# Two-layer decoder with four-branch gated attention, cross-attention and two feed-forward blocks

A Trainium2 kernel in raw Bass, and a series of changes to it. Each change is traced through the code, then its result is given.

The kernel runs `L = 2` layers on separate engine streams ordered by counting semaphores. Weights arrive as 222 units per layer through `RAW_SLOTS = 3` slots; ACT and DVE split each unit into a high and a low part in a ring of `WT_SLOTS = 6` slots, `AHEAD = 5` units before PE takes it. In `attend`, PE walks 32 gate units (the steps) and 8 branch units, and the gate steps also carry the scores, transposes and value products of `NSLOT = 21` attention slots, while DVE and ACT run the softmax between them through one score bank, one transpose bank and two halves of `pS` and `pT`. Finished head pairs leave PSUM banks 6 and 7 through `pair_hi` on ACT and `pair_lo` on DVE into four slots of `oTh` and `oTl`. Branch units multiply those slots by their weights, and DVE's `merge` combines the results with the `gates` tiles that ACT's `gate_tanh` wrote.

## The inputs

The reference program's inputs, by name, type and shape:

~~~text
x: float32 [1, 256, 1024]
mem: float32 [1, 256, 1024]
positions: int32 [1, 256]
ln_g: float32 [2, 4, 1024]
ln_b: float32 [2, 4, 1024]
ffn1_w_in: float32 [2, 1024, 5632]
ffn1_w_out: float32 [2, 2816, 1024]
ffn2_w_in: float32 [2, 1024, 5632]
ffn2_w_out: float32 [2, 2816, 1024]
w_in: float32 [2, 1024, 6704]
b_in: float32 [2, 6704]
w_branch: float32 [2, 4, 256, 1024]
w_o: float32 [2, 1024, 1024]
mla_q_norm: float32 [2, 256]
mla_w_uq: float32 [2, 256, 384]
mla_kv_norm: float32 [2, 128]
mla_w_ukv: float32 [2, 128, 512]
nsa_cmp_pos: float32 [2, 2, 32, 64]
nsa_cmp_w1: float32 [2, 2, 2048, 256]
nsa_cmp_w2: float32 [2, 2, 256, 64]
xa_w_q: float32 [2, 1024, 256]
xa_w_kv: float32 [2, 1024, 512]
xa_w_o: float32 [2, 256, 1024]
~~~

## The kernel

This version passes the check below. Parts that the changes do not touch are left out, as marked.

~~~python
from contextlib import ExitStack
import numpy as np
import concourse.bass as bass
from concourse import mybir
F32 = mybir.dt.float32
F32R = mybir.dt.float32r
I32 = mybir.dt.int32
ACT = mybir.ActivationFunctionType
ALU = mybir.AluOpType
AX = mybir.AxisListType
P = 128
D = 1024
S = 256
L = 2
FF = 2816
KT = D // P
TT = S // P
FT = FF // P
HD = 64
NH = 4
CMP = 15
CMPW = 16
WINDOW = 80
SCALE = HD ** -0.5
SCALE_D = 96 ** -0.5
ALPHA = (2 * L) ** 0.25
LN_EPS = 1e-5
RMS_EPS = 1e-6
NEG = -1e30
RAW_SLOTS = 3
WT_SLOTS = 6
AHEAD = WT_SLOTS - 1
A_Q, A_K, A_V, B_Q, B_KC, B_KS, B_VS, B_KW, B_VW, B_G = 0, 256, 512, 768, 1024, 1152, 1216, 1280, 1344, 1408
C_Q, C_K, C_V, C_F, D_CQ, D_CKV, D_KR, G_M = 1420, 1676, 1932, 2188, 2192, 2448, 2576, 2608
BRANCHES = (3, 2, 0, 1)
PROJ = [("col", D_CQ), ("col", D_CQ + 128), ("col", D_CKV), ("kr",), ("col", B_KC), ("pair", B_KS),
        ("col", B_Q), ("col", B_Q + 128), ("pair", B_VS),
        ("col", C_Q), ("col", C_Q + 128), ("col", C_K), ("col", C_K + 128), ("half", C_V, 0), ("half", C_V, 1),
        ("uq", 0), ("uq", 1), ("ukv",)] + [("w1", br, c) for br in range(2) for c in range(4)] + [
        ("col", A_Q), ("col", A_Q + 128), ("col", A_K), ("col", A_K + 128), ("half", A_V, 0), ("half", A_V, 1),
        ("w2", 0), ("w2", 1)]
MIXER = list(PROJ)
AFTER_GATE = {8: (0, 0), 10: (0, 1), 13: (1, 0), 16: (1, 1), 20: (2, 0), 24: (2, 1), 28: (3, 0), 31: (3, 1)}
for _s in range(4 * KT):
    MIXER += [("gate", *divmod(_s, KT))]
    if _s in AFTER_GATE:
        MIXER += [("branch", *AFTER_GATE[_s])]
MIXER += [("wo", _k) for _k in range(KT)]
MIXER += [("xk", 0), ("xk", 1), ("xv", 0), ("xv", 1), ("xq", 0), ("xq", 1), ("xo", 0), ("xo", 1)]
FFN_UNITS = 3 * FT
MIX0 = FFN_UNITS
FFN2_0 = MIX0 + len(MIXER)
UNITS = FFN2_0 + FFN_UNITS
assert UNITS % WT_SLOTS == 0 and UNITS % RAW_SLOTS == 0 and WT_SLOTS == 6 and RAW_SLOTS == 3
PA = ["dcq0", "dcq1", "dckv", "kc", "ks", "bq0", "bq1", "ssq", "cq0", "cq1", "ck0", "ck1", "kn0", "kn1",
      "aq0", "aq1", "ak0", "ak1", "cmp"] + [f"gate{b}_{n}" for b in range(4) for n in range(KT)]
PD = ["kr", "gf", "vs", "cv", "q0", "q1", "q2", "q3", "vd0", "vd1", "hid0", "decay", "hid1", "turn0",
      "turn1", "av"] + [f"y{b}_{n}" for b in range(4) for n in range(KT)]
MAIN_PA = {0: "dcq0", 1: "dcq1", 2: "dckv", 4: "kc", 5: "ks", 6: "bq0", 7: "bq1", 9: "cq0", 10: "cq1",
           11: "ck0", 12: "ck1", 26: "aq0", 27: "aq1", 28: "ak0", 29: "ak1"}
U_KR, U_VS, U_CV, U_UQ, U_UKV, U_W1, U_AV, U_W2 = (PROJ.index(u) for u in (
    ("kr",), ("pair", B_VS), ("half", C_V, 0), ("uq", 0), ("ukv",), ("w1", 0, 0), ("half", A_V, 0), ("w2", 0)))
NPROJ = len(PROJ)
U_WO = NPROJ + 40
U_X = U_WO + KT
ENDS_UNIT = {name: n for n, name in MAIN_PA.items()}
ENDS_UNIT |= {"kr": U_KR, "vs": U_VS, "cv": U_CV + 1, "q1": U_UQ, "q3": U_UQ + 1, "vd1": U_UKV,
              "hid0": U_W1 + 3, "hid1": U_W1 + 7, "av": U_AV + 1, "cmp": U_W2 + 1}
for _n, _u in enumerate(MIXER):
    if _u[0] == "gate":
        ENDS_UNIT[f"gate{_u[1]}_{_u[2]}"] = _n
    if _u[0] == "branch":
        ENDS_UNIT[f"y{_u[1]}_{4 * _u[2] + 3}"] = _n
PA_MID = [n for n in PA if n not in ENDS_UNIT]
PD_MID = [n for n in PD if n not in ENDS_UNIT]
HEADS = [(0, h, "d") for h in range(NH)] + [(1, h, "c") for h in range(NH)] + [(2, h, "a") for h in range(NH)]
CMP_SLOT = len(HEADS)
HEADS += [(3, 0, "cmp")] + [(3, h, kind) for h in range(NH) for kind in ("s", "w")]
NSLOT = len(HEADS)
PAIR_AT = {3: 0, 5: 1, 7: 2, 9: 3, 11: 4, 13: 5, 18: 6, 22: 7}
PAIR_END = {pair: step - 2 for step, pair in PAIR_AT.items()}
PAIRS = 8
BIAS = {"dcq0": 0, "dcq1": 1, "dckv": 2, "kr": 3, "kc": 4, "ks": 5, "bq0": 6, "bq1": 7, "cq0": 8, "cq1": 9,
        "ck0": 10, "ck1": 11, "aq0": 12, "aq1": 13, "ak0": 14, "ak1": 15}
NB = 48
GB0 = 16
LNG, LNB, POS, QN, KN, HALF = NB, NB + 32, NB + 64, NB + 96, NB + 98, NB + 99
NCOLS = HALF + 32
C_ID, C_CAUSAL, C_ALIBI, C_TRI = 0, 128, 384, 384 + 8 * 256
C_CMPB, C_CMPM = C_TRI + 256, C_TRI + 256 + 128
C_INV, C_OFF, C_PHASE, C_SEL = C_CMPM + 128, C_CMPM + 129, C_CMPM + 130, C_CMPM + 131
NCONST = C_SEL + 16
TWO_PI = 2 * np.pi
PI_1 = float(np.float32(6.28125))
PI_2 = 0.0019350051879882812
PI_3 = float(np.float32(TWO_PI - PI_1 - PI_2))
ROUND = float(1.5 * 2 ** 23)
# ... lines 98 to 131 left out
def build(nc, a, out):
    with ExitStack() as ctx:
        def sb(name, shape, dt=F32):
            return ctx.enter_context(nc.sbuf_tensor(name, shape, dt))
        def sem(name):
            return ctx.enter_context(nc.semaphore(name))
# ... lines 138 to 177 left out
        ps = ctx.enter_context(nc.psum_tensor("ps", [P, 8, 512], F32))
# ... lines 179 to 226 left out
        def col(i):
            return cur[:, i:i + 1]
        def k_rows(w):
            return w.rearrange("(kt p) n -> p kt n", p=P)
        def ffn_source(w_in, w_out, l, what, f):
            if what == "out":
                return w_out[l].rearrange("(f p) n -> f p n", p=P)[f]
            return k_rows(w_in[l]).rearrange("p kt (c f j) -> c f p kt j", c=2, f=FT)[0 if what == "g" else 1][f]
# ... lines 235 to 311 left out
        PLAIN = ("ffn",)
        def unit_at(j):
            return MIXER[j - MIX0] if MIX0 <= j < FFN2_0 else PLAIN
        def units_before(l, j, more=0):
            return l * UNITS + more * 6 + j
        def raw_fills(l, j, more=0):
            return l * (UNITS // RAW_SLOTS) + more * 2 + j // RAW_SLOTS + 1
        def at(l, per_layer, n):
            return l * per_layer + n
        def unit_done(l, j, more=0):
            return units_before(l, j, more) + 1 + WT_SLOTS
        def signal(name):
            return units_used if name in ENDS_UNIT else pa_ready if name in PA else pd_ready
        def ready(l, name):
            if name in ENDS_UNIT:
                return units_used, unit_done(l, MIX0 + ENDS_UNIT[name])
            own = PA_MID if name in PA else PD_MID
            return (pa_ready if name in PA else pd_ready), at(l, len(own), own.index(name) + 1)
        def free(l, name):
            own = PA if name in PA else PD
            return (pa_out if name in PA else pd_out), at(l, len(own), own.index(name) + 1)
        def evacuated(l, name):
            own = PA if name in PA else PD
            return (pa_out if name in PA else pd_out), at(l, len(own), own.index(name) + 3)
# ... lines 336 to 345 left out
                def bias_rows(r0, at_, n):
                    sp.dma_start(rows[l * NB + r0:l * NB + r0 + n, 0, :],
                                 b[at_:at_ + n * P].rearrange("(r c) -> r c", c=P)).then_inc(const_in, 16)
                def bias_part(r0, c0, at_, n):
                    sp.dma_start(rows[l * NB + r0:l * NB + r0 + 1, 0, c0:c0 + n],
                                 b[at_:at_ + n].unsqueeze(0)).then_inc(const_in, 16)
# ... lines 352 to 367 left out
            def load(src, dst, l, j, more=0):
                sp.wait_ge(lo_done, units_before(l, j, more) + 1)
                sp.dma_start(dst, src).then_inc(raw_in[j % RAW_SLOTS], 16)
# ... lines 371 to 401 left out
        N_CONST_DMAS = 4 + L * 15 + 5
# ... lines 403 to 414 left out
            def norm(l, s):
                pool.wait_ge(x_done, at(l, 4 * TT, TT * s + TT))
                pool.dma_start(gb[:, 0, :], a["ln_g"][l][s:s + 1, :].broadcast_to([P, D])).then_inc(gb_in, 16)
                pool.dma_start(gb[:, 1, :], a["ln_b"][l][s:s + 1, :].broadcast_to([P, D])).then_inc(gb_in, 16)
                for t in range(TT):
                    pool.wait_ge(stat_done, at(l, 4 * TT, TT * s + t + 1))
                    pool.tensor_tensor(rstd[:, t:t + 1], vare[:, t:t + 1], mhalf[:, :], ALU.pow).then_inc(rstd_done, 1)
                pool.wait_ge(tp_ready, at(l, 16, 8 + 4 * s + 4))
                pool.wait_ge(gb_in, at(l, 4 * 32, 32 * s + 32))
                for t in range(TT):
                    pool.tensor_tensor(xb[:, t, :], xb[:, t, :], gb[:, 0, :], ALU.mult).then_inc(x_mul, 1)
                    pool.wait_ge(x_mul, at(l, 4 * TT, TT * s + t + 1))
                    pool.tensor_tensor(xb[:, t, :], xb[:, t, :], gb[:, 1, :], ALU.add).then_inc(x_done, 1)
# ... lines 428 to 437 left out
        def tp_bank(q):
            return ps[:, 6 + q % 2, :].rearrange("p (k t n) -> p k t n", k=2, t=TT)
        def pa_tile(name):
            return ps[:, PA.index(name) % 2, :]
        def pd_tile(name):
            return ps[:, 2 + PD.index(name) % 2, :]
        S_BANK = ps[:, 4, :]
        PT_BANK = ps[:, 5, :]
        def o_bank(pair):
            return ps[:, 6 + pair % 2, 0:S]
        def value_tile(kind, h, t):
# ... lines 449 to 455 left out
        def _(pe):
            def mm3(o, lh, ll, rh, rl, first, last):
                pe.matmul(o, lh, rh, start=first, stop=False)
                pe.matmul(o, lh, rl, start=False, stop=False)
                return pe.matmul(o, ll, rh, start=False, stop=last)
# ... lines 461 to 468 left out
            def take(l, j, more=0):
                pe.wait_ge(lo_done, units_before(l, j, more) + RAW_SLOTS + 1)
                s_ = j % WT_SLOTS
                return wh[:, s_, :], wl[:, s_, :]
# ... lines 473 to 479 left out
            transpose_in(0, 1, xb)
            def feature_tile(o, h_, l_, l, ln=None):
                hv, lv = (w.rearrange("p (kt n) -> p kt n", kt=KT) for w in (h_, l_))
                for k in range(KT):
                    if ln is not None and k % 2 == 0:
                        pe.wait_ge(xT_ready, at(l, 16, 4 * ln + k // 2 + 1))
                    last = mm3(o, hv[:, k, :], lv[:, k, :], xTh[:, k, :], xTl[:, k, :], k == 0, k == KT - 1)
                return last
            def half_units(l, j, o, xh=xTh, xl=xTl):
                parts = [[w.rearrange("p (kt n) -> p kt n", kt=4) for w in take(l, j + i)] for i in range(2)]
                for t in range(TT):
# ... lines 491 to 496 left out
                return last
            def token_tile(o, h_, l_, n, xh=xTh, xl=xTl):
                hv, lv = (w[:, 0:KT * n].rearrange("p (kt n) -> p kt n", kt=KT) for w in (h_, l_))
                for t in range(TT):
# ... lines 501 to 504 left out
            def ffn(l, which, j0, ln):
                def hidden(f, j, more=0, ln_=None):
                    h_, l_ = take(l, j, more)
                    pe.wait_ge(gu_out, at(l, 2 * FT, FT * which + f + 1) + more * 2)
                    feature_tile(ps[:, 4 + f % 2, 0:S], h_, l_, l, ln_).then_inc(units_used, 1)
                    h_, l_ = take(l, j + 1, more)
                    feature_tile(ps[:, 4 + f % 2, S:2 * S], h_, l_, l).then_inc(units_used, 1)
                def down(f, j, more=0):
                    h_, l_ = take(l, j, more)
# ... lines 514 to 531 left out
            def scores(l, n):
                b, h, kind = HEADS[n]
                pe.wait_ge(s_out, at(l, NSLOT, n + 1))
                o = S_BANK
                if kind == "cmp":
                    for q in range(TT):
                        for hh in (0, 2):
                            i = (q * NH + hh) * CMPW
                            last = pe.matmul(o[:, i:i + 2 * CMPW], qB[:, hh // 2, P * q:P * q + P], kcmp[:, :],
                                             start=True, stop=True)
                    last.then_inc(s_ready, 1)
                    return
                for q in range(TT):
                    ob = o[:, 0:P] if q == 0 else o[:, P:3 * P]
                    nk = P * (q + 1)
                    if kind == "d":
                        last = pe.matmul(ob, qD[:, h, P * q:P * q + P], kD[:, h, 0:nk], start=True, stop=True)
                        continue
                    r = slice(64 * (h % 2), 64 * (h % 2) + 64)
                    qq = {"c": qC, "a": qA}.get(kind, qB)[r, h // 2, P * q:P * q + P]
                    if kind in "sw":
                        kk = kB[r, 0 if kind == "s" else 1, 0:nk]
                    else:
                        kk = (kC if kind == "c" else kA)[r, h // 2, 0:nk]
                    last = pe.matmul(ob, qq, kk, start=True, stop=(kind != "c"))
                    if kind == "c":
                        last = pe.matmul(ob, lq[:, h, P * q:P * q + P], rk[:, h, 0:nk], start=False, stop=True)
                last.then_inc(s_ready, 1)
            def turn(l, n):
                pe.wait_ge(p_ready, at(l, NSLOT, n + 1))
                pe.wait_ge(pt_out, at(l, NSLOT, n + 1))
                for i in range(2 if HEADS[n][2] == "cmp" else 3):
                    src = (pc[:, i, :, :].rearrange("p h c -> p (h c)") if HEADS[n][2] == "cmp"
                           else pS[:, n % 2, P * i:P * i + P])
                    last = pe.transpose(PT_BANK[:, P * i:P * i + P], src, ident)
                last.then_inc(pt_ready, 1)
            def cmp_values(h):
                r = slice(32 * h, 32 * h + CMPW)
                return pe.matmul(o_bank(6 + h // 2)[64 * (h % 2):64 * (h % 2) + 64, :], vcmp[r, :], pcT[r, :],
                                 start=True, stop=False)
            def values(l, n):
                b, h, kind = HEADS[n]
                pair = 2 * b + h // 2
                pe.wait_ge(pt_out, at(l, NSLOT, n + 2))
                if kind == "cmp":
                    pe.wait_ge(o_out, at(l, PAIRS, 6 + 1))
                    cmp_values(0)
                    cmp_values(1).then_inc(pv_done, 1)
                    return
                if kind == "s" and h == 2:
                    pe.wait_ge(o_out, at(l, PAIRS, 7 + 1))
                    cmp_values(2)
                    cmp_values(3)
                if kind in "dca" and h % 2 == 0:
                    pe.wait_ge(o_out, at(l, PAIRS, pair + 1))
                o = o_bank(pair)[64 * (h % 2):64 * (h % 2) + 64, :]
                pe.matmul(o, value_tile(kind, h, 0), pT[:, n % 2, 0:S], start=kind in "dca", stop=False)
                last = pe.matmul(o[:, P:S], value_tile(kind, h, 1), pT[:, n % 2, S:S + P], start=False,
                                 stop=kind != "s")
                last.then_inc(pv_done, 1)
            def project(l):
                for n in range(NPROJ):
                    if n in (U_CV, U_AV):
                        name = "cv" if n == U_CV else "av"
                        pe.wait_ge(*free(l, name))
                        half_units(l, MIX0 + n, pd_tile(name)).then_inc(signal(name), 1)
                        continue
                    if n in (U_CV + 1, U_AV + 1):
                        continue
                    h_, l_ = take(l, MIX0 + n)
                    if n in MAIN_PA:
                        name = MAIN_PA[n]
                        pe.wait_ge(*free(l, name))
                        feature_tile(pa_tile(name)[:, 0:S], h_, l_, l, 2 if n == 0 else None).then_inc(signal(name), 1)
                    elif n == U_KR:
                        pe.wait_ge(*free(l, "kr"))
                        feature_tile(pd_tile("kr")[:, 0:S], h_, l_, l).then_inc(signal("kr"), 1)
                    elif n == U_VS:
                        pe.wait_ge(*free(l, "vs"))
                        o = pd_tile("vs")[:, 0:S].rearrange("p (t n) -> p t n", t=TT)
                        token_tile(o, h_, l_, P).then_inc(signal("vs"), 1)
                    elif n in (U_UQ, U_UQ + 1):
                        if n == U_UQ:
                            pe.wait_ge(cqn_ready, at(l, 1, 1))
                        for h in range(2):
                            name = f"q{2 * (n - U_UQ) + h}"
                            pe.wait_ge(*free(l, name))
                            for k in range(2):
                                c0 = 256 * k + P * h
                                last = mm3(pd_tile(name)[:, 0:S], h_[:, c0:c0 + P], l_[:, c0:c0 + P],
                                           oTh[:, k, :], oTl[:, k, :], k == 0, k == 1)
                            last.then_inc(signal(name), 1)
                    elif n == U_UKV:
                        for i in range(2):
                            pe.wait_ge(*free(l, f"kn{i}"))
                            mm3(pa_tile(f"kn{i}")[:, 0:S], h_[:, P * i:P * i + P], l_[:, P * i:P * i + P],
                                oTh[:, 2, :], oTl[:, 2, :], True, True).then_inc(signal(f"kn{i}"), 1)
                        for t in range(TT):
                            pe.wait_ge(*free(l, f"vd{t}"))
                            mm3(pd_tile(f"vd{t}")[:, 0:S], oTh[:, 2, P * t:P * t + P], oTl[:, 2, P * t:P * t + P],
                                h_[:, 256:512], l_[:, 256:512], True, True).then_inc(signal(f"vd{t}"), 1)
                    elif U_W1 <= n < U_W1 + 8:
                        br, c = divmod(n - U_W1, 4)
# ... lines 635 to 645 left out
                    elif n == U_W2:
                        pe.wait_ge(hid_ready, at(l, 2, 1))
                        pe.wait_ge(*free(l, "cmp"))
                        wvh, wvl = (w[:, 0:256].rearrange("p (kt n) -> p kt n", kt=2) for w in (h_, l_))
                        for k in range(2):
# ... lines 651 to 653 left out
                    elif n == U_W2 + 1:
                        pe.wait_ge(hid_ready, at(l, 2, 2))
                        wvh, wvl = (w[:, 0:256].rearrange("p (kt n) -> p kt n", kt=2) for w in (h_, l_))
                        for k in range(2):
                            last = mm3(pa_tile("cmp")[:, 64:128], hvh[:, k, :, :].rearrange("p h c -> p (h c)"),
                                       hvl[:, k, :, :].rearrange("p h c -> p (h c)"),
                                       wvh[:, k, 0:HD], wvl[:, k, 0:HD], k == 0, k == 1)
                        last.then_inc(signal("cmp"), 1)
                    if n == 5:
                        pe.wait_ge(*evacuated(l, "kr"))
                        pe.wait_ge(*free(l, "gf"))
                        for t in range(TT):
                            last = pe.matmul(pd_tile("gf")[:, 16 * t:16 * t + 16], krt[64:80, P * t:P * t + P],
                                             ident[64:80, 64:80], start=True, stop=True)
                        last.then_inc(signal("gf"), 1)
                    if n in (U_W1 + 7, U_W1 + 11):
                        br = (n - U_W1 - 7) // 4
                        pe.wait_ge(gelu_done, at(l, 2, br + 1))
                        pe.wait_ge(*free(l, f"turn{br}"))
                        for k in range(2):
                            last = pe.matmul(pd_tile(f"turn{br}")[:, CMPW * k:CMPW * k + CMPW],
                                             hx[:, br, P * k:P * k + P], ident[0:CMPW, 0:CMPW], start=True, stop=True)
                        last.then_inc(signal(f"turn{br}"), 1)
                    if n == 7:
                        pe.wait_ge(sq_done, at(l, 1, 1))
                        pe.wait_ge(*free(l, "ssq"))
                        o = pa_tile("ssq")
                        for k in range(2):
                            pe.matmul(o[:, 0:S], ones[:, :], sq[:, k, :], start=(k == 0), stop=(k == 1))
                        pe.matmul(o[:, S:2 * S], ones[:, :], sq[:, 2, :], start=True, stop=True)\
                            .then_inc(signal("ssq"), 1)
                    if n == U_W1 + 3:
                        pe.wait_ge(ls_ready, at(l, 1, 1))
                        pe.wait_ge(*free(l, "decay"))
                        o = pd_tile("decay")[0:8, 0:S]
                        tri = const[:, C_TRI:C_TRI + S]
                        pe.matmul(o, ls8[:, 0, :], tri, start=True, stop=False)
                        pe.matmul(o[:, P:S], ls8[:, 1, :], tri[:, 0:P], start=False, stop=True)\
                            .then_inc(signal("decay"), 1)
            def attend(l):
                pe.wait_ge(kr_sum, at(l, 2, 2))
                step = 0
                for n in range(NPROJ, U_WO):
                    kind, b, i = MIXER[n]
                    h_, l_ = take(l, MIX0 + n)
                    if kind == "gate":
                        if step == 8:
                            pe.wait_ge(*evacuated(l, "cmp"))
                            pe.wait_ge(*evacuated(l, "av"))
                        if step < NSLOT:
                            scores(l, step)
                        name = f"gate{b}_{i}"
                        pe.wait_ge(*free(l, name))
                        hv, lv = (w.rearrange("p (kt n) -> p kt n", kt=KT) for w in (h_, l_))
                        for k in range(KT):
                            if k == KT // 2 and 1 <= step <= NSLOT:
                                turn(l, step - 1)
                            last = mm3(pa_tile(name)[:, 0:S], hv[:, k, :], lv[:, k, :], xTh[:, k, :], xTl[:, k, :],
                                       k == 0, k == KT - 1)
                        last.then_inc(signal(name), 1)
                        if 1 <= step <= NSLOT:
                            values(l, step - 1)
                        step += 1
                        continue
                    if i == 0:
                        pe.wait_ge(o_out, at(l, PAIRS, 2 * b + 2 + 2))
                    wvh, wvl = (w.rearrange("p (kt n) -> p kt n", kt=2) for w in (h_, l_))
                    for q in range(4):
                        name = f"y{b}_{4 * i + q}"
                        pe.wait_ge(*free(l, name))
                        for k in range(2):
                            s_ = 2 * (b % 2) + k
                            last = mm3(pd_tile(name)[:, 0:S], wvh[:, k, P * q:P * q + P], wvl[:, k, P * q:P * q + P],
                                       oTh[:, s_, :], oTl[:, s_, :], k == 0, k == 1)
                        last.then_inc(signal(name), 1)
            def merged_out(l):
                for k in range(KT):
                    h_, l_ = take(l, MIX0 + U_WO + k)
                    pe.wait_ge(z_ready, at(l, KT, k + 1))
                    for t in range(TT):
# ... lines 734 to 740 left out
            def cross(l):
# ... lines 742 to 752 left out
                for i in range(2):
                    h_, l_ = take(l, j0 + 4 + i)
                    if i == 0:
                        pe.wait_ge(xk_out, at(l, 1, 1))
                    feature_tile(ps[:, 4, S * i:S * i + S], h_, l_, l, 3 if i == 0 else None).then_inc(units_used, 1)
                pe.wait_ge(xq_out, at(l, 1, 1))
                pe.wait_ge(xv_out, at(l, 1, 1))
# ... lines 760 to 810 left out
        def _(act):
# ... lines 812 to 821 left out
            def ahead(l, j, more=0):
                if j + AHEAD < UNITS:
                    split_hi(l, j + AHEAD, more)
# ... lines 825 to 839 left out
            def silu(l, f, up, more=0):
                act.wait_ge(units_used, unit_done(l, up, more))
                act.activation(hs[:, f % 2, :], ps[:, 4 + f % 2, 0:256], ACT.Silu).then_inc(silu_done, 1)
            def ffn(l, j0):
# ... lines 844 to 847 left out
                ahead(l, j0 + 4)
                def turn(j, i=0):
                    ahead(l, j, i)
                    silu(l, 1, j - 2, i)
                    for n in range(1, 4):
                        ahead(l, j + n, i)
                    silu(l, 2, j + 1, i)
                    ahead(l, j + 4, i)
                    ahead(l, j + 5, i)
# ... lines 857 to 861 left out
            def pa_wait(l, name):
                act.wait_ge(*ready(l, name))
                return pa_tile(name)
            def pa_main(l, name):
                src = pa_wait(l, name)[:, 0:S]
                bcol = col(BIAS[name])
                if name in ("dcq0", "dcq1", "dckv"):
                    i = ("dcq0", "dcq1", "dckv").index(name)
                    act.activation(cqf[:, i, :], src, ACT.Identity, bias=bcol).then_inc(pa_out, 1)
                elif name == "kc":
                    for i in range(2):
                        r = slice(64 * i, 64 * i + 64)
                        act.activation(x2[0:64, i, :], src[r, :], ACT.Identity, bias=bcol[r, :])
                        last = act.activation(x2[64:128, i, 0:S - 1], src[r, 1:S], ACT.Identity, bias=bcol[r, :])
                    last.then_inc(pa_out, 1)
                elif name == "ks":
                    for i in range(2):
                        r = slice(64 * i, 64 * i + 64)
                        act.activation(kB[0:64, i, :], src[r, :], ACT.Identity, bias=bcol[r, :])
                        last = act.activation(kB[64:128, i, :], src[r, :], ACT.Identity, bias=bcol[r, :])
                    last.then_inc(pa_out, 1)
                else:
                    dst = {"bq": qB, "cq": qC, "ck": kC, "aq": qA, "ak": kA}[name[:2]][:, int(name[2]), :]
                    act.activation(dst, src, ACT.Identity, bias=bcol).then_inc(pa_out, 1)
            def exp_head(l, n):
                if HEADS[n][2] == "cmp":
                    act.wait_ge(s_max, at(l, NSLOT, n + 1))
                    act.activation(pc[:, :, :, 0:CMPW], pc[:, :, :, 0:CMPW], ACT.Exp).then_inc(p_exp, 1)
                    return
                act.wait_ge(s_max, at(l, NSLOT, n + 1))
                i = n % 2
                act.activation(pS[:, i, 0:P], pS[:, i, 0:P], ACT.Exp, bias=stat[:, i, 1, 0:1], accum_out=stat[:, i, 2, 0:1])
                act.activation(pS[:, i, P:3 * P], pS[:, i, P:3 * P], ACT.Exp, bias=stat[:, i, 1, 1:2],
                               accum_out=stat[:, i, 2, 1:2]).then_inc(p_exp, 1)
            def copy_turned(l, n):
                act.wait_ge(pt_ready, at(l, NSLOT, n + 1))
                if HEADS[n][2] == "cmp":
                    act.activation(pcT[:, :], PT_BANK[:, 0:S], ACT.Copy).then_inc(pt_out, 1)
                    return
                if n >= 2:
                    act.wait_ge(pv_done, at(l, NSLOT, n - 1))
                act.activation(pT[:, n % 2, 0:3 * P], PT_BANK[:, 0:3 * P], ACT.Copy).then_inc(pt_out, 1)
            def pair_hi(l, pair):
                act.wait_ge(pv_done, at(l, NSLOT, PAIR_END[pair] + 1))
                s_ = pair % 4
                act.activation(oTh[:, s_, :], o_bank(pair), ACT.Copy).then_inc(o_hi, 1)
            def mixer(l):
                for n in range(NPROJ):
                    if n - 1 in MAIN_PA:
                        pa_main(l, MAIN_PA[n - 1])
                    if n == 9:
                        src = pa_wait(l, "ssq")
                        act.activation(rms[:, 0, :], src[:, 0:S], ACT.Sqrt, bias=eps_rms[:, 0:1], scale=1.0 / 256)
                        act.activation(rms[:, 1, :], src[:, S:2 * S], ACT.Sqrt, bias=eps_rms[:, 0:1], scale=1.0 / 128)\
                            .then_inc(pa_out, 1)
                        act.wait_ge(*evacuated(l, "kr"))
                        act.activation(krs[0:32, :], krt[32:64, :], ACT.Copy).then_inc(kr_shift, 1)
                    if n == 12:
                        act.wait_ge(kr_added, at(l, 1, 1))
                        src = krs[0:32, :].unsqueeze(1).broadcast_to([32, NH, S])
                        act.activation(kD[64:96, :, :], src, ACT.Copy).then_inc(kr_sum, 1)
                        act.activation(kD[96:128, :, :], src, ACT.Copy).then_inc(kr_sum, 1)
                        act.wait_ge(*evacuated(l, "gf"))
                        act.activation(gth[:, :, :], gl[:, :, 0:12], ACT.Tanh, scale=0.5).then_inc(gth_done, 1)
                        act.wait_ge(fx_abs, at(l, 1, 1))
                        act.activation(fx[:, 2, :, :], fx[:, 1, :, :], ACT.Exp, scale=-1.0).then_inc(fx_exp, 1)
                        act.wait_ge(fx_exp, at(l, 1, 1))
                        act.activation(fx[:, 3, :, :], fx[:, 2, :, :], ACT.Ln, bias=1.0).then_inc(fx_ln, 1)
                    if n == U_UKV:
                        for i in range(2):
                            src = pa_wait(l, f"kn{i}")
                            act.activation(kD[0:64, 2 * i, :], src[0:64, 0:S], ACT.Copy)
                            act.activation(kD[0:64, 2 * i + 1, :], src[64:128, 0:S], ACT.Copy).then_inc(pa_out, 1)
                    if n in (U_W1 + 5, U_W1 + 9):
                        br = 0 if n == U_W1 + 5 else 1
                        act.wait_ge(hu_done, at(l, 2, br + 1))
                        act.activation(hu[:, br, :], hu[:, br, :], ACT.Tanh, scale=0.7978845608028654).then_inc(hg_done, 1)
                    ahead(l, MIX0 + n)
                step = 0
                for n in range(NPROJ, U_WO):
                    if n == NPROJ:
                        src = pa_wait(l, "cmp")
                        act.activation(kcmp[0:64, 0:CMPW], src[0:64, 0:CMPW], ACT.Copy)
                        act.activation(kcmp[64:128, CMPW:2 * CMPW], src[64:128, 0:CMPW], ACT.Copy)
                        act.activation(vcmp[:, :], src[:, 64:128], ACT.Copy).then_inc(pa_out, 1)
                    if MIXER[n - 1][0] == "gate":
                        gate_tanh(l, step - 1)
                    ahead(l, MIX0 + n)
                    if MIXER[n][0] != "gate":
                        continue
                    if step in PAIR_AT:
                        pair_hi(l, PAIR_AT[step])
                    if step < NSLOT:
                        exp_head(l, step)
                    if 1 <= step <= NSLOT:
                        copy_turned(l, step - 1)
                    step += 1
                for k in range(KT):
                    act.wait_ge(y_out, at(l, 3 * KT, 2 * KT + k + 1))
                    act.activation(xTh[:, k, :], z[:, k, :], ACT.Copy, scale=0.5).then_inc(zh_done, 1)
                    ahead(l, MIX0 + U_WO + k)
            def gate_tanh(l, g):
                b, n = divmod(g, KT)
                src = pa_wait(l, f"gate{b}_{n}")[:, 0:S]
                if b == 2:
                    act.wait_ge(*evacuated(l, f"y0_{n}"))
                if b == 3:
                    act.wait_ge(y_out, at(l, 3 * KT, n + 1))
                act.activation(gates[:, KT * (b % 2) + n, :], src, ACT.Tanh, bias=col(HALF + BRANCHES[b] * KT + n),
                               scale=0.5).then_inc(pa_out, 1)
            def cross(l):
                j0 = MIX0 + U_X
                normalise(l, 1)
                evacuate(l, 3, 1)
# ... lines 976 to 1026 left out
        def _(dve):
# ... lines 1028 to 1034 left out
            def ahead(l, j, more=0):
                if j + AHEAD < UNITS:
                    split_lo(l, j + AHEAD, more)
            def split_act(fh, fl, src):
                dve.tensor_copy(fh, src)
                dve.drain()
                return dve.tensor_tensor(fl, src, fh.bitcast(F32), ALU.subtract)
            def split_x(l, idx, th=xTh, tl=xTl):
                for q in range(4):
                    dve.wait_ge(xf_done, at(l, 32, 8 * idx + 2 * q + 2))
                    k = slice(2 * q, 2 * q + 2)
                    split_act(th[:, k, :], tl[:, k, :], z[:, k, :]).then_inc(xT_ready, 1)
            def norm(l, s, j_end):
                for t in range(TT):
                    if t == 0:
                        dve.wait_ge(acc_ready, at(l, 4, s + 1))
                    else:
                        dve.wait_ge(units_used, unit_done(l, j_end))
                    dve.wait_ge(x_done, at(l, 4 * TT, TT * s + t + 1))
                    acc = ps[:, 2 * t:2 * t + 2, :].rearrange("p a b -> p (a b)")
                    dve.scalar_tensor_tensor(xb[:, t, :], xb[:, t, :], ALPHA, acc, ALU.mult, ALU.add)
                    dve.drain()
                    for c in range(2):
                        dve.bn_stats(bst[:, t, c, :], xb[:, t, 512 * c:512 * c + 512])
                    dve.drain()
                    dve.bn_aggr(mv[:, t, :], bst[:, t, :, :].rearrange("p c s -> p (c s)"))
                    dve.drain()
                    dve.tensor_scalar(vare[:, t:t + 1], mv[:, t, 1:2], LN_EPS, None, ALU.add).then_inc(stat_done, 1)
                for t in range(TT):
                    dve.wait_ge(rstd_done, at(l, 4 * TT, TT * s + t + 1))
                    dve.scalar_tensor_tensor(nmr[:, t:t + 1], mv[:, t, 0:1], -1.0, rstd[:, t:t + 1], ALU.mult, ALU.mult)\
                        .then_inc(nm_done, 1)
# ... lines 1067 to 1073 left out
            def ffn(l, which, j0):
# ... lines 1075 to 1078 left out
                ahead(l, j0 + 4)
                def turn(j, i=0):
                    f = 1 + (j - j0 - 5) // 3
                    ahead(l, j, i)
                    hidden(l, which, f, i)
                    for n in range(1, 4):
                        ahead(l, j + n, i)
                    hidden(l, which, f + 1, i)
                    ahead(l, j + 4, i)
                    ahead(l, j + 5, i)
# ... lines 1089 to 1093 left out
            def pd_wait(l, name):
                dve.wait_ge(*ready(l, name))
                return pd_tile(name)
# ... lines 1097 to 1101 left out
            def softmax_max(l, n):
                b, h, kind = HEADS[n]
                dve.wait_ge(s_ready, at(l, NSLOT, n + 1))
                i = n % 2
                src = S_BANK
# ... lines 1107 to 1118 left out
                if n >= 2:
                    dve.wait_ge(pt_ready, at(l, NSLOT, n - 1))
                dve.memset(fence[:, :], 0.0)
                dve.tensor_tensor_reduce(pS[:, i, 0:P], src[:, 0:P], bias_table(kind, h, 0), scale, -3.4e38,
# ... lines 1123 to 1127 left out
            def softmax_norm(l, n):
                b, h, kind = HEADS[n]
                dve.wait_ge(p_exp, at(l, NSLOT, n + 1))
                i = n % 2
                if kind == "cmp":
# ... lines 1133 to 1161 left out
                last.then_inc(p_ready, 1)
            def pair_lo(l, pair):
                dve.wait_ge(o_hi, at(l, PAIRS, pair + 1))
                s_ = pair % 4
                dve.tensor_tensor(oTl[:, s_, :], o_bank(pair), oTh[:, s_, :].bitcast(F32), ALU.subtract).then_inc(o_out, 1)
            def merge(l, b, tiles):
                for n in tiles:
                    src = pd_wait(l, f"y{b}_{n}")[:, 0:S]
                    g = gates[:, KT * (b % 2) + n, :]
                    dve.wait_ge(*evacuated(l, f"gate{b}_{n}"))
                    dst = z[:, n, :] if b == 0 else g
                    dve.scalar_tensor_tensor(dst, g, 1.0, src, ALU.add, ALU.mult).then_inc(pd_out, 1)
# ... lines 1174 to 1177 left out
            def mixer(l):
                for n in range(NPROJ):
                    if n == 3:
                        dve.wait_ge(*evacuated(l, "dckv"))
                        dve.tensor_tensor(sq, cqf, cqf, ALU.mult).then_inc(sq_done, 1)
                    if n == 4:
# ... lines 1184 to 1187 left out
                    if n == 6:
                        dve.wait_ge(*evacuated(l, "kc"))
                        for br in range(2):
                            for lp in range(16):
# ... lines 1192 to 1199 left out
                    if n == 10:
                        dve.wait_ge(*evacuated(l, "ssq"))
                        dve.reciprocal(rms, rms)
                        dve.drain()
# ... lines 1204 to 1260 left out
                    if n in (U_W1 + 9, U_W1 + 13):
                        br = (n - U_W1 - 9) // 4
                        src = pd_wait(l, f"turn{br}")[:, 0:2 * CMPW]
                        dve.tensor_scalar(hT[:, :, :].rearrange("p k c -> p (k c)"), src, 0.5, None, ALU.mult)\
                            .then_inc(pd_out, 1)
# ... lines 1266 to 1278 left out
                for n in range(NPROJ, U_WO):
# ... lines 1280 to 1284 left out
                    if step in PAIR_AT:
                        pair_lo(l, PAIR_AT[step])
                    if step < NSLOT:
                        softmax_max(l, step)
                    ahead(l, MIX0 + n)
                    if step < NSLOT:
                        softmax_norm(l, step)
                    step += 1
                for k in range(KT):
                    dve.wait_ge(zh_done, at(l, KT, k + 1))
                    dve.scalar_tensor_tensor(xTl[:, k, :], z[:, k, :], 0.5, xTh[:, k, :].bitcast(F32), ALU.mult,
                                             ALU.subtract).then_inc(z_ready, 1)
                    ahead(l, MIX0 + U_WO + k)
            def cross(l):
                j0 = MIX0 + U_X
                norm(l, 1, j0 - 1)
                split_x(l, 3)
                dve.wait_ge(units_used, unit_done(l, j0 + 3))
                dve.tensor_copy(xv[:, :, :].rearrange("p t n -> p (t n)"), ps[:, 5, :]).then_inc(xv_out, 1)
                for i in range(5):
                    ahead(l, j0 + i)
                def maxima(h):
                    dve.wait_ge(xs_ready, at(l, NH, h + 1))
                    i = h % 2
                    dve.tensor_reduce(stat[:, i, 0, :], ps[:, h, :].rearrange("p (q k) -> p q k", q=TT), AX.X, ALU.max)
                    dve.drain()
                    dve.tensor_scalar(stat[:, i, 1, :], stat[:, i, 0, :], -SCALE, None, ALU.mult).then_inc(xmax, 1)
                maxima(0)
                ahead(l, j0 + 5)
                for h in range(NH):
                    if h + 1 < NH:
                        maxima(h + 1)
                    dve.wait_ge(xexp, at(l, NH, h + 1))
                    i = h % 2
                    dve.reciprocal(stat[:, i, 3, :], stat[:, i, 2, :])
                    dve.drain()
                    for q in range(TT):
                        last = dve.tensor_scalar(pS[:, i, S * q:S * q + S], pS[:, i, S * q:S * q + S],
                                                 stat[:, i, 3, q:q + 1], None, ALU.mult)
                    last.then_inc(xp_ready, 1)
                for k in range(2):
                    dve.wait_ge(xo_hi, at(l, 2, k + 1))
                    dve.tensor_tensor(oTl[:, k, :], ps[:, 7 if k == 0 else 4, 0:S], oTh[:, k, :].bitcast(F32),
                                      ALU.subtract).then_inc(xo_out, 1)
# ... lines 1329 to 1381 left out
_INPUTS = ("x", "mem", "positions", "ln_g", "ln_b", "ffn1_w_in", "ffn1_w_out", "ffn2_w_in", "ffn2_w_out", "w_in",
           "b_in", "w_branch", "w_o", "mla_q_norm", "mla_w_uq", "mla_kv_norm", "mla_w_ukv", "nsa_cmp_pos",
           "nsa_cmp_w1", "nsa_cmp_w2", "xa_w_q", "xa_w_kv", "xa_w_o")
def kernel(**inputs):
# ... lines 1386 to 1389 left out
    for name in _INPUTS:
        v = np.ascontiguousarray(inputs[name])
        arrays["in_" + name] = v
        a[name] = nc.dram_tensor("in_" + name, v.shape, mybir.dt.from_np(v.dtype), kind="ExternalInput").ap()
    arrays["in_const"] = constants()
    a["const"] = nc.dram_tensor("in_const", (P, NCONST), F32, kind="ExternalInput").ap()
    out = nc.dram_tensor("out_0", (1, S, D), F32, kind="ExternalOutput").ap()
# ... lines 1397 to 1400 left out
~~~

## The check

Each version is built for the chip and then run in the instruction-level simulator with its race detector on. The run must end, and the outputs must be finite and agree with the reference within bounds. A version can fail by a data race (a PSUM bank conflict among them), a semaphore race, a deadlock, NaN or inf, wrong values, a read of memory that it has not written, or a refusal by the build. The simulator fills memory that was never written with NaN and refuses most reads of bytes that still belong to an earlier tile.

## Change 1, to the kernel above

~~~diff
--- before.py
+++ after.py
@@ -40,11 +40,12 @@
         ("col", A_Q), ("col", A_Q + 128), ("col", A_K), ("col", A_K + 128), ("half", A_V, 0), ("half", A_V, 1),
         ("w2", 0), ("w2", 1)]
 MIXER = list(PROJ)
-AFTER_GATE = {8: (0, 0), 10: (0, 1), 13: (1, 0), 16: (1, 1), 20: (2, 0), 24: (2, 1), 28: (3, 0), 31: (3, 1)}
-for _s in range(4 * KT):
-    MIXER += [("gate", *divmod(_s, KT))]
-    if _s in AFTER_GATE:
-        MIXER += [("branch", *AFTER_GATE[_s])]
+for _b in range(4):
+    for _n in range(KT):
+        MIXER += [("gate", _b, _n)]
+        if _b and _n in (1, 4):
+            MIXER += [("branch", _b - 1, _n // 4)]
+MIXER += [("branch", 3, 0), ("branch", 3, 1)]
 MIXER += [("wo", _k) for _k in range(KT)]
 MIXER += [("xk", 0), ("xk", 1), ("xv", 0), ("xv", 1), ("xq", 0), ("xq", 1), ("xo", 0), ("xo", 1)]
 FFN_UNITS = 3 * FT
~~~

The `AFTER_GATE` table is replaced by a loop that places the two units of each of the first three branches after the second and fifth gate units of the next branch, and branch 3's after all gates. Two things are to be checked: whether `oTh` and `oTl` keep each pair until both branch units have read it, and whether `gate_tanh` overwrites a `gates` tile only after `merge` has consumed it.

`pair_hi` writes slot `s_ = pair % 4`, so pair 4 reuses slot 0 of pair 0, at step 11. Both units of branch 0 read slots 0 and 1, and the loop places them after gates (1, 1) and (1, 4), steps 9 and 12. `pair_hi` for pair 4 waits only for `pv_done` at 10, which `values(l, 9)` gives in PE's step 10. `pair_lo` follows in DVE's step 11, ahead of `softmax_max(l, 11)`, and PE's `scores(l, 12)` waits for that call to release the S bank.

So when the second unit runs, slot 0 already holds pair 4, properly ordered and therefore no race. Its only pair guard, the `o_out` wait, sits under `if i == 0:`. Tiles `y0_4` to `y0_7` take a head pair of branch 2 in place of pair 0. Branch 1 fails alike: pair 6 takes slot 2 at step 18, and its second unit follows step 20.

`gate_tanh` waits for `evacuated(l, f"y0_{n}")` when `b == 2` and for `y_out` at n + 1 when `b == 3`, so the `gates` tiles hold. The outputs are finite but wrong.

Verdict: it gives wrong values.

Result: the version gave wrong values.

~~~text
output 0 (1, 256, 1024): relative error 9.626e-01 (under 2e-2 is asked for); farthest at (0, 118, 680): 1.1144698858261108 for -4.288628101348877
~~~

## Change 2, to the kernel above

~~~diff
--- before.py
+++ after.py
@@ -40,11 +40,9 @@
         ("col", A_Q), ("col", A_Q + 128), ("col", A_K), ("col", A_K + 128), ("half", A_V, 0), ("half", A_V, 1),
         ("w2", 0), ("w2", 1)]
 MIXER = list(PROJ)
-AFTER_GATE = {8: (0, 0), 10: (0, 1), 13: (1, 0), 16: (1, 1), 20: (2, 0), 24: (2, 1), 28: (3, 0), 31: (3, 1)}
-for _s in range(4 * KT):
-    MIXER += [("gate", *divmod(_s, KT))]
-    if _s in AFTER_GATE:
-        MIXER += [("branch", *AFTER_GATE[_s])]
+for _b in range(4):
+    MIXER += [("gate", _b, _n) for _n in range(KT)]
+    MIXER += [("branch", _b, _h) for _h in range(2)]
 MIXER += [("wo", _k) for _k in range(KT)]
 MIXER += [("xk", 0), ("xk", 1), ("xv", 0), ("xv", 1), ("xq", 0), ("xq", 1), ("xo", 0), ("xo", 1)]
 FFN_UNITS = 3 * FT
~~~

The `AFTER_GATE` table is replaced by a loop that emits all eight gate units of a branch and then both of its branch units. Two things are to be checked: whether each branch's pairs are in `oTh` and `oTl` when it reads them and stay until its second unit is done, and whether PE, ACT and DVE pass two adjacent branch units without a circular wait.

Branch units now follow steps 7, 15, 23 and 31. `pair_lo` treats pairs 0 to 7 at steps 3, 5, 7, 9, 11, 13, 18 and 22. A first unit waits for `o_out` at `2 * b + 2 + 2`; less the two counts that stand for banks 6 and 7 being free, that is 2b + 2 pairs, all handled at earlier steps. Slots return with `pair % 4`: pairs 4 to 7 wait for `pv_done` at 10, 12, 17 and 21, given in PE's steps 10, 12, 17 and 21. Branch 0 was issued before step 8 and branch 1 before step 16. Matmuls complete in program order (the Trainium skill's TensorE page), so both units have read their slots.

Each branch unit's weights are split five iterations earlier. `merge` needs `gate{b}_7`; on ACT the first branch iteration has `MIXER[n - 1][0] == "gate"`, so `gate_tanh(l, step - 1)` runs before `continue`. The second iteration only calls `ahead`, whose unit takes the first branch unit's slot. PE finishes that unit once tiles 0 and 1 merge and free their two banks for tiles 2 and 3, and their gates are ready. No wait points forward.

Verdict: it passes the check.

Result: the version passed the check.

## Change 3, on top of change 2

~~~diff
--- before.py
+++ after.py
@@ -75,8 +75,8 @@
 CMP_SLOT = len(HEADS)
 HEADS += [(3, 0, "cmp")] + [(3, h, kind) for h in range(NH) for kind in ("s", "w")]
 NSLOT = len(HEADS)
-PAIR_AT = {3: 0, 5: 1, 7: 2, 9: 3, 11: 4, 13: 5, 18: 6, 22: 7}
-PAIR_END = {pair: step - 2 for step, pair in PAIR_AT.items()}
+PAIR_AT = {4: 0, 6: 1, 8: 2, 10: 3, 12: 4, 14: 5, 19: 6, 23: 7}
+PAIR_END = {pair: step - 3 for step, pair in PAIR_AT.items()}
 PAIRS = 8
 BIAS = {"dcq0": 0, "dcq1": 1, "dckv": 2, "kr": 3, "kc": 4, "ks": 5, "bq0": 6, "bq1": 7, "cq0": 8, "cq1": 9,
         "ck0": 10, "ck1": 11, "aq0": 12, "aq1": 13, "ak0": 14, "ak1": 15}
@@ -690,14 +690,13 @@
                             .then_inc(signal("decay"), 1)
             def attend(l):
                 pe.wait_ge(kr_sum, at(l, 2, 2))
+                pe.wait_ge(*evacuated(l, "cmp"))
+                pe.wait_ge(*evacuated(l, "av"))
                 step = 0
                 for n in range(NPROJ, U_WO):
                     kind, b, i = MIXER[n]
                     h_, l_ = take(l, MIX0 + n)
                     if kind == "gate":
-                        if step == 8:
-                            pe.wait_ge(*evacuated(l, "cmp"))
-                            pe.wait_ge(*evacuated(l, "av"))
                         if step < NSLOT:
                             scores(l, step)
                         name = f"gate{b}_{i}"
@@ -905,6 +904,7 @@
                 act.activation(oTh[:, s_, :], o_bank(pair), ACT.Copy).then_inc(o_hi, 1)
             def mixer(l):
                 for n in range(NPROJ):
+                    ahead(l, MIX0 + n)
                     if n - 1 in MAIN_PA:
                         pa_main(l, MAIN_PA[n - 1])
                     if n == 9:
@@ -934,25 +934,25 @@
                         br = 0 if n == U_W1 + 5 else 1
                         act.wait_ge(hu_done, at(l, 2, br + 1))
                         act.activation(hu[:, br, :], hu[:, br, :], ACT.Tanh, scale=0.7978845608028654).then_inc(hg_done, 1)
-                    ahead(l, MIX0 + n)
                 step = 0
                 for n in range(NPROJ, U_WO):
+                    ahead(l, MIX0 + n)
                     if n == NPROJ:
                         src = pa_wait(l, "cmp")
                         act.activation(kcmp[0:64, 0:CMPW], src[0:64, 0:CMPW], ACT.Copy)
                         act.activation(kcmp[64:128, CMPW:2 * CMPW], src[64:128, 0:CMPW], ACT.Copy)
                         act.activation(vcmp[:, :], src[:, 64:128], ACT.Copy).then_inc(pa_out, 1)
+                    is_gate = MIXER[n][0] == "gate"
+                    if is_gate and 2 <= step < NSLOT + 2:
+                        copy_turned(l, step - 2)
                     if MIXER[n - 1][0] == "gate":
                         gate_tanh(l, step - 1)
-                    ahead(l, MIX0 + n)
-                    if MIXER[n][0] != "gate":
+                    if not is_gate:
                         continue
+                    if step < NSLOT:
+                        exp_head(l, step)
                     if step in PAIR_AT:
                         pair_hi(l, PAIR_AT[step])
-                    if step < NSLOT:
-                        exp_head(l, step)
-                    if 1 <= step <= NSLOT:
-                        copy_turned(l, step - 1)
                     step += 1
                 for k in range(KT):
                     act.wait_ge(y_out, at(l, 3 * KT, 2 * KT + k + 1))
~~~

`PAIR_AT` moves one step later, PE awaits `cmp` and `av` before its `attend` loop, and ACT calls `ahead` first, delays `copy_turned` a step and puts `exp_head` before `pair_hi`. Two things are to be checked: whether ACT reaches `copy_turned` without needing units PE issues after the `values` awaiting it, and whether ACT's `s_max` and DVE's `o_hi` waits can both be met at `PAIR_AT` steps.

PE's `values(l, s - 1)` in step s waits for the copy of slot s - 1, which ACT now issues in step s + 1, behind `ahead`. With `AHEAD` 5 and six slots, `ahead` for unit n reuses the slot of unit n - 1. Between two gates that is gate s, which PE counts in `units_used` before `values`, so the copy is reached. After step 7 two branch units intervene, where `is_gate` is false. The second one's `ahead` needs branch (0, 0) read, but PE issues that behind `values(l, 6)`, whose copy waits for ACT's step 8. A circle lies there.

An earlier one closes at step 4, the first key of `PAIR_AT`. ACT's `exp_head(l, 4)` waits for `s_max` at 5, with four `softmax_max` calls done. DVE runs `pair_lo(l, 0)` before `softmax_max(l, 4)` and waits for `o_hi` at 1. Only `pair_hi(l, 0)` raises it, and ACT has that behind `exp_head(l, 4)`. PE cannot help: its `values(l, 3)` needs a copy from ACT's step 5. Step 4 precedes step 7, so the engines stop here.

Verdict: it deadlocks.

Result: the version deadlocked.

~~~text
DeadlockException: Deadlock detected!
simulate(): machine quiescent with 21 timeline(s) still parked — deadlock:
  Core 0: ACT waits for DVE, DVE waits for ACT.
  The program has branches, so an instruction said to be still to come may never run.
  Core 0: ACT is stuck at I-5540 (Activation, kernel.py:890): s_max (Sem150) is 4 and must be
~~~
